# A change to a kernel

A Trainium2 kernel in Tile for eight cores. Each change is traced through the code before it is run; then its result is given, and at the end why.

## The inputs

From the reference program:

~~~python
D_MODEL = 1024
BATCH = 1
SEQ = 256
DEPTH = 2
GRID_W = 64
CTX_LEN = 256
N_MIXERS = 2
EPS = 1e-6
HY_SHORT_K = 3
HY_EMB_BANDS = 16
HY_EMB_DIM = 1 + 2 * HY_EMB_BANDS
HY_FILTER_HIDDEN = 64
HY_INNER_MLPS = 2
HY_DECAY_TARGET = 1e-2
HY_FAST_DECAY_PCT = 0.3
HY_SLOW_DECAY_PCT = 1.5
MLA_HEADS = D_MODEL // 128
MLA_NOPE = 128
MLA_ROPE = 64
MLA_QK = MLA_NOPE + MLA_ROPE
MLA_V = 128
MLA_Q_LORA = 384
MLA_KV_LORA = 256
ROPE_BASE = 10000.0
Q_BLOCK = 128
SOFTMAX_SCALE = MLA_QK ** -0.5
N_EXPERTS = 16
N_GROUPS = 4
EXPERTS_PER_GROUP = N_EXPERTS // N_GROUPS
TOPK_GROUPS = 1
TOP_K = 2
D_EXPERT = 512
D_SHARED = 512
kernel_name = "hybrid_hyena_mla_grouped_moe_dit"
F32 = jnp.float32
~~~

The reference program's inputs, by name, type and shape, before any split over the cores:

~~~text
x: bfloat16 [1, 256, 1024]
c: bfloat16 [1, 1024]
ctx: bfloat16 [1, 256, 1024]
c_ctx: bfloat16 [1024]
ada_w: bfloat16 [2, 1024, 6144]
ada_b: bfloat16 [2, 6144]
norm_mix_g: bfloat16 [2, 1024]
norm_ffn_g: bfloat16 [2, 1024]
hy_in_w: bfloat16 [1, 1024, 3072]
hy_in_b: bfloat16 [1, 3072]
hy_conv_w: bfloat16 [1, 3, 3072]
hy_conv_b: bfloat16 [1, 3072]
hy_f_w1: bfloat16 [1, 33, 64]
hy_f_b1: bfloat16 [1, 64]
hy_f_w2: bfloat16 [1, 2, 64, 64]
hy_f_b2: bfloat16 [1, 2, 64]
hy_f_w3: bfloat16 [1, 64, 2048]
hy_sin_freq: bfloat16 [1, 64]
hy_f_bias: bfloat16 [1, 1024]
hy_out_w: bfloat16 [1, 1024, 1024]
hy_out_b: bfloat16 [1, 1024]
mla_wq_down: bfloat16 [1, 1024, 384]
mla_q_norm_g: bfloat16 [1, 384]
mla_wq_up: bfloat16 [1, 384, 1536]
mla_wkv_down: bfloat16 [1, 1024, 320]
mla_kv_norm_g: bfloat16 [1, 256]
mla_wkv_up: bfloat16 [1, 256, 2048]
mla_q_head_g: bfloat16 [1, 192]
mla_k_head_g: bfloat16 [1, 192]
mla_wo: bfloat16 [1, 1024, 1024]
router_w: bfloat16 [1024, 16]
router_bias: bfloat16 [16]
exp_w1: bfloat16 [2, 16, 1024, 512]
exp_w3: bfloat16 [2, 16, 1024, 512]
exp_w2: bfloat16 [2, 16, 512, 1024]
sh_w1: bfloat16 [2, 1024, 512]
sh_w3: bfloat16 [2, 1024, 512]
sh_w2: bfloat16 [2, 512, 1024]
~~~

## The kernel

This version passes the check below. Parts that the changes do not touch are left out, as marked.

~~~python
import math
import ml_dtypes
import numpy as np
import concourse.bass as bass
import concourse.tile as tile
from concourse import mybir
from concourse.kernels.custom_comms.mesh import (
    tile_mesh_allgather_device,
    tile_mesh_alltoall_device,
)
AF = mybir.ActivationFunctionType
ALU = mybir.AluOpType
AX = mybir.AxisListType
F32 = mybir.dt.float32
BF16 = mybir.dt.bfloat16
F16 = mybir.dt.float16
I32 = mybir.dt.int32
PSUM = bass.MemoryType.PSUM
ALL8 = ("core_a", "core_b", "hbm")
GROUPS = [list(range(8))]
EPS = 1e-6
OVERFLOW = True
D = 1024
L = 256
def input_shard_spec():
    return {
        "c": (None, ALL8),
        "c_ctx": (ALL8,),
        "ada_w": (None, ALL8, None),
        "exp_w1": (None, ALL8, None, None),
        "exp_w3": (None, ALL8, None, None),
        "exp_w2": (None, ALL8, None, None),
        "mla_wq_up": (None, None, ALL8),
        "mla_wkv_up": (None, None, ALL8),
    }
def _bf(a):
    return np.ascontiguousarray(a.astype(ml_dtypes.bfloat16))
def _constants():
# ... lines 39 to 75 left out
    pr = np.zeros((4, 4, 3))
    order = {(i, j): r for r, (i, j) in enumerate([(0, 1), (0, 2), (0, 3), (1, 2), (1, 3), (2, 3)])}
    for g in range(4):
        for i in range(4):
            for jj, j in enumerate([q for q in range(4) if q != i]):
                pr[g, i, jj] = 24 - (6 * g + order[min(i, j), max(i, j)])
    out["prio"] = np.ascontiguousarray(np.broadcast_to(pr.reshape(1, 48), (64, 48)).astype(np.float32))
    return out
def kernel(tc, ins, outs, dump=None):
    nc = tc.nc
    if dump is None:
        dump = lambda name, ap: None
    K = {k: nc.inline_tensor(v, name="cst_" + k) for k, v in _constants().items()}
    pid = nc.partition_id()
    ctxs = []
    def pool(name, bufs, space=None):
        cm = (
            tc.tile_pool(name=name, bufs=bufs, space=space)
            if space is not None
            else tc.tile_pool(name=name, bufs=bufs)
        )
        p = cm.__enter__()
        ctxs.append(cm)
        return p
    wp = pool("weights", 1)
    wk = pool("work", 2)
    pmm = pool("pmm", 4, PSUM)
    pbp = pool("pbp", 1, PSUM)
    ptr = pool("ptr", 2, PSUM)
    psm = pool("psm", 1, PSUM)
    ecm = tc.tile_pool(name="early", bufs=1)
    ep = ecm.__enter__()
    cur = [ep]
    PERSIST = {"adab", "vb", "ones", "modB", "gs_f0", "gs_m1", "gs_f1", "rwx", "rbx", "x1", "onesf", "epsb"}
    EARLY = {"ada0a", "vecA", "zt", "fw1", "fw2", "fw3", "decay", "dftf", "dfti", "inw", "ada0b", "ada1", "outw", "rw",
             "rbias", "xt_x0", "xt_x1", "xt_ctx0", "xt_ctx1"}
    def sb(shape, dt, name, tag=None):
        return (wp if name in PERSIST else cur[0]).tile(shape, dt, name=name, tag=tag or name)
    def mm(shape=(128, 512)):
        return pmm.tile(list(shape), F32, name="mm", tag="mm")
    def load(shape, dt, name, src, eng=None, p=None, tag=None):
        t = (p or (ep if name in EARLY else wp)).tile(shape, dt, name=name, tag=tag or name)
        (eng or nc.sync).dma_start(t[:], src)
        return t
    def gate(inst, after, why="exchange first"):
        tc.add_manual_dep(inst.ins, after.ins.name, mybir.DependencyInfo(mybir.DependencyClass.Sync, mybir.DependencyReason.DATA),
                          reason=why)
    def order(inst, after):
        tc.add_manual_dep(inst.ins, after.ins.name,
                          mybir.DependencyInfo(mybir.DependencyClass.NoSync, mybir.DependencyReason.SCHED_ONLY), reason="queue order")
    chain = []
    def paced(dst, src, depth=4):
        d = nc.sync.dma_start(dst, src)
        if len(chain) >= depth:
            gate(d, chain[-depth], "pace")
        chain.append(d)
        return d
    def rws(ap):
        return ap.flatten().rearrange("(r c) -> r c", c=128)
    my = bass.ds(pid * 128, 128)
    ccol = sb([128, 2], BF16, "ccol")
    nc.sync.dma_start(ccol[:, 0:1], ins["c"][0, :].unsqueeze(1))
    nc.sync.dma_start(ccol[:, 1:2], ins["c_ctx"][:].unsqueeze(1))
    def ada_chunk(n):
        t = ep.tile([128, 2048], BF16, name="ada", tag="ada", bufs=4)
        nc.sync.dma_start(t[:], ins["ada_w"][n // 3, :, (n % 3) * 2048 : (n % 3 + 1) * 2048])
        return t
    ada = [ada_chunk(0)]
    vec1 = ep.tile([128, 2, 128], BF16, name="vec1")
    nc.gpsimd.memset(vec1[:, 1, :], 0.0)
    rows = {}
    def vrow(t, base, name, n, src, cols=128, c0=0, eng=None):
        if c0 == 0:
            rows[name] = (base, vrow.next)
            vrow.next += n
        r = rows[name][1]
        (eng or nc.gpsimd).dma_start(t[r : r + n, c0 : c0 + cols], src)
    vrow.next = 0
    ident = load([128, 128], BF16, "ident", K["ident"][:, :], eng=nc.scalar)
    xt = ep.tile([128, 4, D], BF16, name="xt")
    for i in range(4):
        nc.sync.dma_start(xt[:, i, :], ins[("x", "ctx")[i // 2]][0, (i % 2) * 128 : (i % 2 + 1) * 128, :])
    zt = load([33, L], F32, "zt", K["zt"][:, :], eng=nc.scalar)
    fw1 = load([33, 64], BF16, "fw1", ins["hy_f_w1"][0], eng=nc.scalar)
    vrow.next = 0
    v1 = vec1[:, 1, :]
    vrow(v1, 128, "freq", 1, ins["hy_sin_freq"][0:1, :], cols=64)
    vrow(v1, 128, "b1", 1, ins["hy_f_b1"][0:1, :], cols=64)
    vrow(v1, 128, "b2", 2, ins["hy_f_b2"][0, :, :], cols=64)
    vrow.next = 0
    vrow(vec1[:, 0, :], 0, "adab", 96, rws(ins["ada_b"][:, :]))
    vrow(vec1[:, 0, :], 0, "nmix", 16, rws(ins["norm_mix_g"][:, :]))
    vrow.next = 4
    vrow(v1, 128, "inb", 3, ins["hy_in_b"][0, :].rearrange("(j c) -> j c", j=3)[:, my], eng=nc.sync)
    vrow(v1, 128, "cw", 9, ins["hy_conv_w"][0].flatten().rearrange("(q c) -> q c", q=9)[:, my], eng=nc.sync)
    vrow(v1, 128, "cb", 3, ins["hy_conv_b"][0, :].rearrange("(j c) -> j c", j=3)[:, my], eng=nc.sync)
    fw2 = load([64, 2, 64], BF16, "fw2", ins["hy_f_w2"][0].rearrange("m a b -> a m b"), eng=nc.gpsimd)
    inw = ep.tile([128, 8, 3, 128], BF16, name="inw", tag="inw")
    def load_inw(j):
        return nc.sync.dma_start(
            inw[:, :, j, :],
            ins["hy_in_w"][0, :, j * D : (j + 1) * D].rearrange("(k p) c -> p k c", p=128)[:, :, my],
        )
    ones = sb([128, 128], F16, "ones")
    nc.vector.memset(ones[:], 1.0)
    onesf = sb([128, 128], F32, "onesf")
    nc.vector.memset(onesf[:], 1.0)
    def rsqrt(dst, src, shape, scale, nm):
        c = 0.703952253
        x = wk.tile(shape, F32, name="rs_x" + nm, tag="rs_x")
        y = wk.tile(shape, F32, name="rs_y" + nm, tag="rs_y")
        t = wk.tile(shape, F32, name="rs_t" + nm, tag="rs_t")
        nc.vector.tensor_scalar(x[:], src, scale, EPS, ALU.mult, ALU.add)
        nc.vector.tensor_scalar(y[:].bitcast(I32), x[:].bitcast(I32), -0.5, float(0x5F1FFFF9), ALU.mult, ALU.add)
        nc.vector.scalar_tensor_tensor(t[:], y[:], -1.0, x[:], ALU.mult, ALU.mult)
        nc.vector.tensor_tensor(t[:], t[:], y[:], ALU.mult)
        nc.vector.scalar_tensor_tensor(y[:], t[:], 2.38924456, y[:], ALU.add, ALU.mult)
        nc.vector.scalar_tensor_tensor(t[:], y[:], -0.5 * c * c * c, x[:], ALU.mult, ALU.mult)
        nc.vector.tensor_tensor(t[:], t[:], y[:], ALU.mult)
        nc.vector.scalar_tensor_tensor(dst, t[:], 1.5 * c, y[:], ALU.add, ALU.mult)
    TABLE_EXP, TABLE_SILU = "natural_log_exp_and_others", "silu_and_others"
    def table(name, after, before=None):
        t = nc.scalar.preload_act_table_set(name)
        order(t, after)
        return t
    def rsqrt_act(dst, src, scale, tab):
        order(nc.scalar.activation(dst, src, AF.Ln, scale=scale, bias=epsb[:]), tab)
        return nc.scalar.activation(dst, dst, AF.Exp, scale=-0.5)
    epsb = sb([128, 1], F32, "epsb")
    nc.gpsimd.memset(epsb[:], EPS)
    def allgather(out, in_, pat, sizes=None):
        tile_mesh_allgather_device(tc, out, in_, pat, sizes, replica_groups=GROUPS)
    def alltoall(out, in_):
        tile_mesh_alltoall_device(tc, out, in_, replica_groups=GROUPS)
    warm = sb([128, 1], F32, "warm")
    nc.vector.memset(warm[:], 0.0)
    nc.scalar.activation(warm[:], warm[:], AF.Silu)
    silc = sb([128, 2], F16, "silc")
    nc.scalar.activation(silc[:], ccol[:], AF.Silu)
    pA = psm.tile([128, 16, 2], F32, name="pA", tag="small")
    for j in range(16):
        pAi = nc.tensor.matmul(pA[:, j, :], ada[0][:, j * 128 : (j + 1) * 128], silc[:], start=True, stop=True)
    mA = sb([128, 32], F32, "mA")
    mAi = nc.vector.tensor_copy(mA[:], pA[:].rearrange("p a b -> p (a b)"))
    gA = sb([128, 8, 32], F32, "gA")
    allgather(gA[:], mA[:], "R p c -> S p R c")
    gate(load_inw(1), mAi)
    fw3 = load([64, 2, 128], BF16, "fw3", ins["hy_f_w3"][0].rearrange("a (m c) -> a m c", m=2)[:, :, my])
    decay = load([128, 2, 128], F32, "decay", K["decay"][:, bass.ds(pid, 1), :].rearrange("p o (t c) -> p (o t) c", t=2))
    load_inw(2)
    dftf = load([128, 2, 2, L], F16, "dftf", K["dftf"][:, :].rearrange("p (k s f) -> p k s f", k=2, s=2))
    load_inw(0)
    fbb = load([128, 128], BF16, "fbb", ins["hy_f_bias"][0:1, my].to_broadcast([128, 128]))
    identh = load([128, 128], F16, "identh", K["identh"][:, :])
    ada += [ada_chunk(1), ada_chunk(2)]
    dfti = load([128, 2, 2, L], F16, "dfti", K["dfti"][:, :].rearrange("p (k s f) -> p k s f", k=2, s=2))
    vb = sb([128, 384], F32, "vb")
    def columns(src, base, n):
        pt = ptr.tile([128, D], BF16, name="tr", tag="tr")
        order(nc.tensor.transpose(pt[:, 0:n], src[0:n, :], ident[0:n, 0:n]), pAi)
        nc.vector.tensor_copy(vb[:, base : base + n], pt[:, 0:n])
    columns(vec1[:, 1, :], 128, 32)
    columns(vec1[:, 0, :], 0, 112)
    adab = vb[:, 0:96]
    def col(name, i=0, n=1):
        r = rows[name][0] + rows[name][1] + i
        return vb[:, r : r + n]
    ss = sb([128, 4], F32, "ss")
    junk = [sb([128, D], BF16, "junk0", tag="ur"), sb([128, D], BF16, "junk1", tag="z1")]
    xT = sb([128, 8, 512], BF16, "xT")
    for i in range(4):
        if i % 2 == 0 or i == 3:
            nc.scalar.activation(junk[0][:], xt[:, i, :], AF.Square, accum_out=ss[:, i : i + 1])
        else:
            nc.vector.scalar_tensor_tensor(junk[1][:], xt[:, i, :], 1.0, xt[:, i, :], ALU.mult, ALU.mult,
                                           accum_out=ss[:, i : i + 1])
    for i in range(4):
        pt = ptr.tile([128, D], BF16, name="tr", tag="tr")
        for k in range(8):
            order(nc.tensor.transpose(pt[:, k * 128 : (k + 1) * 128], xt[:, i, k * 128 : (k + 1) * 128], ident[:]), pAi)
        (nc.vector.tensor_copy if i % 2 == 0 else nc.scalar.copy)(
            xT[:, :, i * 128 : (i + 1) * 128], pt[:].rearrange("p (k t) -> p k t", k=8))
    rs = sb([128, 4], F32, "rs4")
    rsqrt(rs[:], ss[:], [128, 4], 1.0 / D, "4")
    diag = sb([128, 4, 128], F32, "diag", tag="z2")
    for i in range(4):
        nc.vector.tensor_scalar(diag[:, i, :], ident[:], rs[:, i : i + 1], None, ALU.mult)
    prb = mm()
    for i in range(4):
        nc.tensor.matmul(prb[:, i * 128 : (i + 1) * 128], onesf[:], diag[:, i, :], start=True, stop=True)
    rbc = sb([128, 512], F32, "rbc")
    nc.scalar.copy(rbc[:], prb[:])
    fw1f = sb([33, 64], F32, "fw1f")
    nc.scalar.copy(fw1f[:], fw1[:])
    fw2f = sb([64, 2, 64], F32, "fw2f")
    nc.scalar.copy(fw2f[:], fw2[:])
    frq = sb([64, 4], F32, "frq")
    nc.vector.tensor_scalar(frq[:, 0:1], col("freq")[0:64], 1.0 / (2 * math.pi), None, ALU.mult)
    for m, nm in enumerate((("b1", 0), ("b2", 0), ("b2", 1))):
        nc.vector.tensor_tensor(frq[:, m + 1 : m + 2], col(*nm)[0:64], frq[:, 0:1], ALU.mult)
    MAGIC = 12582912.0
    hcur = zt
    for m in range(3):
        ph = mm()
        lhs = fw1f[:] if m == 0 else fw2f[:, m - 1, :]
        nc.tensor.matmul(ph[0:64, 0:L], lhs, hcur[:], start=True, stop=True)
        u = wk.tile([64, L], F32, name="fu")
        r = wk.tile([64, L], F32, name="fr")
        nc.vector.tensor_scalar(u[:], ph[0:64, 0:L], frq[:, 0:1], frq[:, m + 1 : m + 2], ALU.mult, ALU.add)
        nc.vector.tensor_scalar(r[:], u[:], MAGIC, MAGIC, ALU.add, ALU.subtract)
        nc.vector.tensor_tensor(u[:], u[:], r[:], ALU.subtract)
        hcur = wk.tile([64, L], F32 if m < 2 else F16, name=f"fh{m}")
        sini = nc.scalar.activation(hcur[:], u[:], AF.Sin, scale=6.283185)
    tabf0 = table(TABLE_EXP, sini)
    modA = sb([128, 16, 2], F32, "modA")
    nc.vector.tensor_reduce(modA[:].rearrange("p a b -> p (a b)"), gA[:].rearrange("p r c -> p c r"), AX.X, ALU.add)
    nc.vector.tensor_tensor(modA[:], modA[:], adab[:, 0:16].unsqueeze(2).to_broadcast([128, 16, 2]), ALU.add)
    gsA = sb([128, 8, 2], F32, "gsA")
    nc.vector.scalar_tensor_tensor(gsA[:], modA[:, 8:16, :], 1.0,
                                   col("nmix", 0, 8).unsqueeze(2).to_broadcast([128, 8, 2]), ALU.add, ALU.mult)
    shA = sb([128, 8, 2], F16, "shA")
    nc.gpsimd.tensor_copy(shA[:], modA[:, 0:8, :])
    dump("modA", modA)
    hT = sb([128, 8, 512], F16, "hT", tag="xt")
    for k in range(8):
        for b in range(2):
            sl = slice(b * 256, (b + 1) * 256)
            if (2 * k + b) % 3 == 2:
                nc.scalar.activation(hT[:, k, sl], xT[:, k, sl], AF.Copy, scale=gsA[:, k, b : b + 1])
            else:
                nc.vector.tensor_scalar(hT[:, k, sl], xT[:, k, sl], gsA[:, k, b : b + 1], None, ALU.mult)
    dump("hT", hT)
    pB = pbp.tile([128, 80, 2], F32, name="pB", tag="pB")
    def pBm(j0, j1):
        for j in range(j0, j1):
            src = ada[j // 16 + 1][:, (j % 16) * 128 : (j % 16 + 1) * 128]
            nc.tensor.matmul(pB[:, j, :], src, silc[:], start=True, stop=True)
    def filter_spectrum():
        pf = mm()
        for t in range(2):
            nc.tensor.matmul(pf[:, t * 256 : (t + 1) * 256], hcur[:, t * 128 : (t + 1) * 128],
                             fw3[:].rearrange("p m c -> p (m c)"), start=True, stop=True)
        hd_ = sb([128, 2, 2, 128], F32, "hdec")
        nc.vector.tensor_tensor(hd_[:], pf[:].rearrange("p (t m c) -> p t m c", t=2, m=2),
                                decay[:].unsqueeze(2).to_broadcast([128, 2, 2, 128]), ALU.mult)
        nc.vector.memset(hd_[0:1, 0, 1, :], 0.0)
        habs = sb([128, 4, 128], F16, "habs")
        nc.scalar.activation(habs[:].rearrange("p a c -> p (a c)"), hd_[:].rearrange("p a b c -> p (a b c)"), AF.Abs)
        pn = psm.tile([128, 128], F32, name="pn", tag="small")
        for q in range(4):
            nc.tensor.matmul(pn[:], ones[:], habs[:, q, :], start=q == 0, stop=q == 3)
        rn = sb([128, 128], F32, "rn")
        nc.vector.reciprocal(rn[:], pn[:])
        hsd = sb([128, 2, 2, 128], F16, "hsd")
        nc.gpsimd.tensor_tensor(hsd[:, :, 0, :], hd_[:, :, 0, :], hd_[:, :, 1, :], ALU.add)
        nc.gpsimd.tensor_tensor(hsd[:, :, 1, :], hd_[:, :, 0, :], hd_[:, :, 1, :], ALU.subtract)
        pk = mm()
        for s in range(2):
            for f in range(2):
                o = pk[:, (s * 2 + f) * 128 : (s * 2 + f + 1) * 128]
                for t in range(2):
                    nc.tensor.matmul(o, dftf[:, t, s, f * 128 : (f + 1) * 128], hsd[:, t, s, :], start=t == 0, stop=t == 1)
        kf = sb([128, 2, 2, 128], F16, "kf")
        nc.vector.tensor_tensor(kf[:].rearrange("p a b c -> p (a b) c"), pk[:].rearrange("p (q c) -> p q c", q=4),
                                rn[:].unsqueeze(1).to_broadcast([128, 4, 128]), ALU.mult)
        nc.gpsimd.tensor_tensor(kf[:, 0], kf[:, 0], fbb[:].unsqueeze(1).to_broadcast([128, 2, 128]), ALU.add)
        return kf
    z = []
    for j in (1, 2, 0):
        pu = mm()
        for k in range(8):
            nc.tensor.matmul(pu[:], inw[:, k, j, :], hT[:, k, :], start=k == 0, stop=k == 7)
        pcs = psm.tile([128, 2], F32, name="pcs", tag="small")
        for k in range(8):
            nc.tensor.matmul(pcs[:], inw[:, k, j, :], shA[:, k, :], start=k == 0, stop=k == 7)
        cst = sb([128, 2], F32, f"cst{j}")
        nc.vector.tensor_scalar(cst[:], pcs[:], col("inb", j), None, ALU.add)
        ur = ep.tile([128, 512], F32, name="ur", tag="ur")
        nc.vector.tensor_tensor(ur[:], pu[:], rbc[:], ALU.mult)
        up = ep.tile([128, 2, 258], F32, name="up", tag="up", bufs=2)
        nc.gpsimd.memset(up[:, :, 0:1], 0.0)
        nc.gpsimd.memset(up[:, :, 257:258], 0.0)
        for b in range(2):
            nc.scalar.activation(up[:, b, 1:257], ur[:, b * 256 : (b + 1) * 256], AF.Identity, bias=cst[:, b : b + 1])
        zz = sb([128, 2, 256], F32, f"z{j}")
        nc.scalar.activation(zz[:], up[:, :, 1:257], AF.Identity, scale=col("cw", 3 + j), bias=col("cb", j))
        nc.vector.scalar_tensor_tensor(zz[:], up[:, :, 0:256], col("cw", j), zz[:], ALU.mult, ALU.add)
        nc.vector.scalar_tensor_tensor(zz[:], up[:, :, 2:258], col("cw", 6 + j), zz[:], ALU.mult, ALU.add)
        z.append(zz)
        if j == 2:
            kf = filter_spectrum()
    z1, zv, z0 = z
    vg = sb([128, 2, 256], F16, "vg")
    nc.vector.tensor_tensor(vg[:], z1[:], zv[:], ALU.mult)
    dump("vg", vg)
    pBm(0, 32)
    pt = ptr.tile([128, D], F16, name="tr", tag="tr")
    for t in range(2):
        for b in range(2):
            q = t * 2 + b
            nc.tensor.transpose(pt[:, q * 128 : (q + 1) * 128], vg[:, b, t * 128 : (t + 1) * 128], identh[:])
    vgT = sb([128, 2, 2, 128], F16, "vgT")
    nc.scalar.copy(vgT[:].rearrange("p a b c -> p (a b c)"), pt[:, 0:512])
    V = []
    for s in range(2):
        pv = mm()
        for f in range(2):
            for t in range(2):
                nc.tensor.matmul(pv[:, f * 256 : (f + 1) * 256], dftf[:, t, s, f * 128 : (f + 1) * 128],
                                 vgT[:, t].rearrange("p b c -> p (b c)"), start=t == 0, stop=t == 1)
        vs = sb([128, 2, 2, 128], F16, f"vs{s}")
        nc.scalar.mul(vs[:].rearrange("p f b c -> p (f b c)"), pv[:], 1.0 / 16)
        V.append(vs[:])
    kre = kf[:, 0].unsqueeze(2).to_broadcast([128, 2, 2, 128])
    kim = kf[:, 1].unsqueeze(2).to_broadcast([128, 2, 2, 128])
    PQ = []
    for a0, a1, op, nm in ((kre, kim, ALU.subtract, "P"), (kim, kre, ALU.add, "Q")):
        ta = ep.tile([128, 2, 2, 128], F16, name="ta", tag="ta", bufs=2)
        tb = ep.tile([128, 2, 2, 128], F16, name="tb", tag="tb", bufs=2)
        nc.vector.tensor_tensor(ta[:], V[0], a0, ALU.mult)
        nc.vector.tensor_tensor(tb[:], V[1], a1, ALU.mult)
        q = sb([128, 2, 2, 128], F16, "spec" + nm)
        nc.vector.tensor_tensor(q[:], ta[:], tb[:], op)
        PQ.append(q)
    py = mm()
    for b in range(2):
        n = 0
        for s in range(2):
# ... lines 404 to 408 left out
    for b in range(2):
        ylast = nc.vector.tensor_tensor(ysend[:, :, b * 32 : (b + 1) * 32],
                                        py[:, b * 256 : (b + 1) * 256].rearrange("p (s t) -> p s t", s=8),
                                        z0[:, b].rearrange("p (s t) -> p s t", s=8), ALU.mult)
    dump("ysend", ysend)
    yall = sb([128, 8, 64], F16, "yall")
    alltoall(yall[:], ysend[:])
    xown = sb([64, D], BF16, "xown")
    nc.sync.dma_start(xown[0:32, :], ins["x"][0, bass.ds(pid * 32, 32), :])
    nc.sync.dma_start(xown[32:64, :], ins["ctx"][0, bass.ds(pid * 32, 32), :])
    ada += [ada_chunk(3), ada_chunk(4)]
    outw = ep.tile([128, 8, D], BF16, name="outw")
    for q in range(4):
        nc.sync.dma_start(outw[:, :, q * 256 : (q + 1) * 256],
                          ins["hy_out_w"][0][:, q * 256 : (q + 1) * 256].rearrange("(k p) c -> p k c", p=128))
    ada += [ada_chunk(5)]
    rw = load([128, 8, 16], BF16, "rw", ins["router_w"][:, :].rearrange("(k p) e -> p k e", p=128))
    rbias = load([64, 16], BF16, "rbias", ins["router_bias"][:].unsqueeze(0).to_broadcast([64, 16]))
    vec2 = ep.tile([128, 128], BF16, name="vec2")
    nc.gpsimd.memset(vec2[:], 0.0)
    vrow.next = 0
    vrow(vec2, 256, "nffn", 16, rws(ins["norm_ffn_g"][:, :]), eng=nc.sync)
    vrow(vec2, 256, "outb", 8, rws(ins["hy_out_b"][:, :]), eng=nc.sync)
    vrow(vec2, 256, "qng", 3, rws(ins["mla_q_norm_g"][:, :]), eng=nc.sync)
    vrow(vec2, 256, "kng", 2, rws(ins["mla_kv_norm_g"][:, :]), eng=nc.sync)
    vrow(vec2, 256, "qhn", 1, ins["mla_q_head_g"][0:1, 0:128], eng=nc.sync)
    vrow(vec2, 256, "khn", 1, ins["mla_k_head_g"][0:1, 0:128], eng=nc.sync)
    swap = (1, 0, 3, 2)
    for nm, key in (("qhr", "mla_q_head_g"), ("khr", "mla_k_head_g")):
        vrow(vec2, 256, nm, 1, ins[key][0:1, 128:192], cols=64, eng=nc.sync)
        for c0 in range(2):
            src = ins[key][0, 128:192].rearrange("(a h c) -> a h c", a=2, h=2)[:, 1 - c0, :].unsqueeze(0)
            r = rows[nm][1]
            dst = vec2[r : r + 1, 64:128].rearrange("p (a h c) -> p a h c", a=2, h=2)[:, :, c0, :]
            nc.sync.dma_start(dst, src)
    suf = load([128, 128], F16, "suf", K["suf"][:, :])
    iota = load([128, 512], F16, "iota", K["iota"][:, :])
    prio = load([64, 48], F32, "prio", K["prio"][:, :])
    W = {}
    def load_parts(t, src, rows_, parts, after=None):
        for h in range(parts):
            sl = slice(h * rows_ // parts, (h + 1) * rows_ // parts)
            d = paced(t[:, sl, :], src[:, sl, :], 8 // (4 // parts) if parts < 4 else 4)
            if after is not None and h == 0:
                gate(d, after)
    def load_exp(i, e, parts, after=None):
        for nm in ("w1", "w3", "w2"):
            rows_ = 4 if nm == "w2" else 8
            t = wp.tile([128, rows_, D if nm == "w2" else 512], BF16, name=f"{nm}_{i}_{e}", tag=f"{nm}_{e}")
            W[i, nm, e] = t
            load_parts(t, ins["exp_" + nm][i, e].rearrange("(k p) f -> p k f", p=128), rows_, parts, after)
            after = None
    def load_shared(i, parts):
        for nm in ("w1", "w3", "w2"):
            rows_ = 4 if nm == "w2" else 8
            t = wp.tile([128, rows_, D if nm == "w2" else 512], BF16, name=f"sh{nm}_{i}", tag=f"sh{nm}")
            W[i, "s" + nm[1]] = t
            load_parts(t, ins["sh_" + nm][i].rearrange("(k p) f -> p k f", p=128), rows_, parts)
    load_exp(0, 0, 2, ylast)
    columns(vec2, 256, 64)
    pBm(32, 80)
    mB = sb([128, 160], F32, "mB")
    nc.vector.tensor_copy(mB[:], pB[:].rearrange("p a b -> p (a b)"))
    gB = sb([128, 8, 160], F32, "gB", tag="inw")
    allgather(gB[:], mB[:], "R p c -> S p R c")
    modB = sb([128, 80, 2], F32, "modB")
    nc.vector.tensor_reduce(modB[:].rearrange("p a b -> p (a b)"), gB[:].rearrange("p r c -> p c r"), AX.X, ALU.add)
    nc.vector.tensor_tensor(modB[:], modB[:], adab[:, 16:96].unsqueeze(2).to_broadcast([128, 80, 2]), ALU.add)
    def modv(layer, which):
        j = layer * 48 + which * 8 - 16
        return modB[:, j : j + 8, :]
    def gains(layer, which, gname, nm):
        t = sb([128, 8, 2], F32, nm)
        nc.vector.scalar_tensor_tensor(t[:], modv(layer, which), 1.0,
                                       col(gname, layer * 8, 8).unsqueeze(2).to_broadcast([128, 8, 2]), ALU.add, ALU.mult)
        return t
    gs_f0 = gains(0, 4, "nffn", "gs_f0")
    gs_m1 = gains(1, 1, "nmix", "gs_m1")
    gs_f1 = gains(1, 4, "nffn", "gs_f1")
    def bc(v, nb, nt):
        return v[:, :, 0:nb].unsqueeze(3).to_broadcast([128, 8, nb, nt])
    pt = ptr.tile([128, D], BF16, name="tr", tag="tr")
    for k in range(8):
        nc.tensor.transpose(pt[:, k * 64 : (k + 1) * 64], xown[:, k * 128 : (k + 1) * 128], ident[0:64, 0:64])
    x0r = sb([128, 8, 2, 32], F32, "x0r")
    gob = sb([128, 8, 2], F32, "gob")
    nc.vector.tensor_tensor(gob[:], modv(0, 2), col("outb", 0, 8).unsqueeze(2).to_broadcast([128, 8, 2]), ALU.mult)
    nc.vector.tensor_tensor(x0r[:], pt[:, 0:512].rearrange("p (k b t) -> p k b t", k=8, b=2), bc(gob, 2, 32), ALU.add)
    rwx = sb([128, 8, 112], BF16, "rwx")
    rbx = sb([64, 96], F32, "rbx")
    rbr = sb([64, 16], F32, "rbr")
    nc.gpsimd.tensor_scalar(rbr[:], rbias[:], 0.5, None, ALU.add)
    nc.gpsimd.tensor_copy(rwx[:, :, 0:48].rearrange("p k (e j) -> p k e j", j=3), rw[:].unsqueeze(3).to_broadcast([128, 8, 16, 3]))
    nc.gpsimd.tensor_copy(rbx[:, 0:48].rearrange("p (e j) -> p e j", j=3), rbr[:].unsqueeze(2).to_broadcast([64, 16, 3]))
    rw4 = rw[:].rearrange("p k (g j) -> p k g j", g=4)
    rb4 = rbr[:].rearrange("p (g j) -> p g j", g=4)
    rwo = rwx[:, :, 48:96].rearrange("p k (g i j) -> p k g i j", g=4, i=4)
    rbo = rbx[:, 48:96].rearrange("p (g i j) -> p g i j", g=4, i=4)
    for ii in range(4):
        for lo, hi in ((0, ii), (ii + 1, 4)):
            if hi > lo:
                d0 = lo if lo < ii else lo - 1
                nc.gpsimd.tensor_copy(rwo[:, :, :, ii, d0 : d0 + hi - lo], rw4[:, :, :, lo:hi])
                nc.gpsimd.tensor_copy(rbo[:, :, ii, d0 : d0 + hi - lo], rb4[:, :, lo:hi])
    nc.gpsimd.tensor_copy(rwx[:, :, 96:112], rw[:])
    def norm_mod(x, nb, nt, gs, sh, nm, tab):
# ... lines 515 to 517 left out
        pss = psm.tile([128, n], F32, name="pss", tag="small")
# ... lines 519 to 529 left out
    def router(hb, n, nm, tab):
        pl = psm.tile([64, 112], F32, name="pl", tag="small")
# ... lines 532 to 554 left out
    C = 128
    def moe(i, x, hb, nb, nt, nm, loads=None):
        n = nb * nt
        Q = n // 16
        T = 8 * n
        ptk = ptr.tile([64, D], F16, name="tr", tag="tr")
# ... lines 561 to 575 left out
        pc = psm.tile([128, Q, 2], F32, name="pc", tag="small")
# ... lines 577 to 588 left out
        def chunk(j):
            io = iota[:, j * C : (j + 1) * C]
            P = sb([128, Q, 2, C], F16, f"P{j}" + nm, tag="P")
# ... lines 592 to 610 left out
            for e in range(2):
# ... lines 612 to 617 left out
                sl = wk.tile([128, 4 * C], F32, name="sl" + nm, tag="sl")
# ... lines 619 to 622 left out
                pgt = ptr.tile([128, T], F16, name="tr", tag="tr")
# ... lines 624 to 636 left out
            for o in range(8):
# ... lines 638 to 640 left out
                for b in range(nb):
# ... lines 642 to 649 left out
                    else:
                        tmp = wk.tile([128, 8, qb, 16], F16, name="ovf", tag="ovf")
# ... lines 652 to 672 left out
        sa = wk.tile([128, 4 * n], F32, name="sa" + nm, tag="sa")
# ... lines 674 to 702 left out
    lcm = tc.tile_pool(name="late", bufs=1, reuse_waits="tile")
# ... lines 704 to 709 left out
    wqd = lp.tile([128, 8, 384], BF16, name="wqd")
    wkvd = lp.tile([128, 8, 320], BF16, name="wkvd")
    wqu = lp.tile([128, 3, 192], BF16, name="wqu")
    wkvu = lp.tile([128, 2, 256], BF16, name="wkvu")
    hb = norm_mod(x1, 2, 32, gs_f0, modv(0, 3), "f0", tabf0)
    def loads0(gbi):
        load_exp(0, 1, 4, gbi)
        paced(wqd[:], ins["mla_wq_down"][0].rearrange("(k p) c -> p k c", p=128))
        paced(wkvd[:], ins["mla_wkv_down"][0].rearrange("(k p) c -> p k c", p=128))
        paced(wqu[:], ins["mla_wq_up"][0].rearrange("(k p) c -> p k c", p=128))
        paced(wkvu[:], ins["mla_wkv_up"][0].rearrange("(k p) c -> p k c", p=128))
        load_shared(0, 4)
    x2 = moe(0, x1, hb, 2, 32, "m0", loads0)
    wo = lp.tile([128, 8, D], BF16, name="wo", tag="wo")
# ... lines 724 to 731 left out
    def prep(op, *args):
        order(op(*args), moe.last["pool" if op == nc.gpsimd.tensor_copy else "dve"])
# ... lines 734 to 741 left out
    SCALE = 192.0 ** -0.5
# ... lines 743 to 762 left out
    pss = psm.tile([128, 96], F32, name="pss2", tag="small")
# ... lines 764 to 779 left out
    pj = psm.tile([128, 64], F32, name="pj", tag="small")
# ... lines 781 to 817 left out
    tq = wk.tile([128, 256], F32, name="tq")
# ... lines 819 to 835 left out
    for qt in range(2):
# ... lines 837 to 846 left out
        pt = ptr.tile([128, 512], F16, name="tr", tag="tr")
# ... lines 848 to 871 left out
        pt = mm()
# ... lines 873 to 882 left out
~~~

## The check

Each version is built for the chip and then run in the instruction-level simulator with its race detector on. The run must end, and the outputs must be finite and agree with the reference within bounds. A version can fail by a data race, a semaphore race, a deadlock, NaN or inf, wrong values, a read of memory that it has not written, or a refusal by the build. The simulator fills memory that was never written with NaN and refuses most reads of bytes that still belong to an earlier tile. Tile gives a tile its slot at its first write; tiles of one tag take their slots in the order in which the code first writes them, while other ready work may be reordered; a deadlock over slots is found when the kernel is built.

## Change 1, to the kernel above

~~~diff
--- before.py
+++ after.py
@@ -159,9 +159,9 @@
     fw1 = load([33, 64], BF16, "fw1", ins["hy_f_w1"][0], eng=nc.scalar)
     vrow.next = 0
     v1 = vec1[:, 1, :]
-    vrow(v1, 128, "freq", 1, ins["hy_sin_freq"][0:1, :], cols=64)
-    vrow(v1, 128, "b1", 1, ins["hy_f_b1"][0:1, :], cols=64)
-    vrow(v1, 128, "b2", 2, ins["hy_f_b2"][0, :, :], cols=64)
+    vrow(v1, 128, "freq", 1, ins["hy_sin_freq"][0:1, :], cols=64, eng=nc.scalar)
+    vrow(v1, 128, "b1", 1, ins["hy_f_b1"][0:1, :], cols=64, eng=nc.scalar)
+    vrow(v1, 128, "b2", 2, ins["hy_f_b2"][0, :, :], cols=64, eng=nc.scalar)
     vrow.next = 0
     vrow(vec1[:, 0, :], 0, "adab", 96, rws(ins["ada_b"][:, :]))
     vrow(vec1[:, 0, :], 0, "nmix", 16, rws(ins["norm_mix_g"][:, :]))
@@ -229,153 +229,185 @@
     identh = load([128, 128], F16, "identh", K["identh"][:, :])
     ada += [ada_chunk(1), ada_chunk(2)]
     dfti = load([128, 2, 2, L], F16, "dfti", K["dfti"][:, :].rearrange("p (k s f) -> p k s f", k=2, s=2))
+    front = tc.manual_schedule(
+        engines={mybir.EngineType.PE, mybir.EngineType.DVE, mybir.EngineType.Activation})
+    front.__enter__()
     vb = sb([128, 384], F32, "vb")
     def columns(src, base, n):
         pt = ptr.tile([128, D], BF16, name="tr", tag="tr")
-        order(nc.tensor.transpose(pt[:, 0:n], src[0:n, :], ident[0:n, 0:n]), pAi)
+        t = nc.tensor.transpose(pt[:, 0:n], src[0:n, :], ident[0:n, 0:n])
         nc.vector.tensor_copy(vb[:, base : base + n], pt[:, 0:n])
-    columns(vec1[:, 1, :], 128, 32)
-    columns(vec1[:, 0, :], 0, 112)
+        return t
     adab = vb[:, 0:96]
     def col(name, i=0, n=1):
         r = rows[name][0] + rows[name][1] + i
         return vb[:, r : r + n]
     ss = sb([128, 4], F32, "ss")
-    junk = [sb([128, D], BF16, "junk0", tag="ur"), sb([128, D], BF16, "junk1", tag="z1")]
     xT = sb([128, 8, 512], BF16, "xT")
-    for i in range(4):
-        if i % 2 == 0 or i == 3:
-            nc.scalar.activation(junk[0][:], xt[:, i, :], AF.Square, accum_out=ss[:, i : i + 1])
+    def square(i, eng):
+        if eng == "act":
+            junk = sb([128, D], BF16, f"junk{i}", tag="z0")
+            nc.scalar.activation(junk[:], xt[:, i, :], AF.Square, accum_out=ss[:, i : i + 1])
         else:
-            nc.vector.scalar_tensor_tensor(junk[1][:], xt[:, i, :], 1.0, xt[:, i, :], ALU.mult, ALU.mult,
+            junk = sb([128, D], BF16, f"junk{i}", tag="z1")
+            nc.vector.scalar_tensor_tensor(junk[:], xt[:, i, :], 1.0, xt[:, i, :], ALU.mult, ALU.mult,
                                            accum_out=ss[:, i : i + 1])
-    for i in range(4):
+    def transpose_x(i, copy):
         pt = ptr.tile([128, D], BF16, name="tr", tag="tr")
         for k in range(8):
-            order(nc.tensor.transpose(pt[:, k * 128 : (k + 1) * 128], xt[:, i, k * 128 : (k + 1) * 128], ident[:]), pAi)
-        (nc.vector.tensor_copy if i % 2 == 0 else nc.scalar.copy)(
-            xT[:, :, i * 128 : (i + 1) * 128], pt[:].rearrange("p (k t) -> p k t", k=8))
-    rs = sb([128, 4], F32, "rs4")
-    rsqrt(rs[:], ss[:], [128, 4], 1.0 / D, "4")
-    diag = sb([128, 4, 128], F32, "diag", tag="z2")
-    for i in range(4):
-        nc.vector.tensor_scalar(diag[:, i, :], ident[:], rs[:, i : i + 1], None, ALU.mult)
-    prb = mm()
-    for i in range(4):
-        nc.tensor.matmul(prb[:, i * 128 : (i + 1) * 128], onesf[:], diag[:, i, :], start=True, stop=True)
-    rbc = sb([128, 512], F32, "rbc")
-    nc.scalar.copy(rbc[:], prb[:])
+            t = nc.tensor.transpose(pt[:, k * 128 : (k + 1) * 128], xt[:, i, k * 128 : (k + 1) * 128], ident[:])
+            if i + k == 0:
+                order(t, pAi)
+        copy(xT[:, :, i * 128 : (i + 1) * 128], pt[:].rearrange("p (k t) -> p k t", k=8))
     fw1f = sb([33, 64], F32, "fw1f")
+    fw2f = sb([64, 2, 64], F32, "fw2f")
+    frq = sb([64, 4], F32, "frq")
+    MAGIC = 12582912.0
+    fh = [zt]
+    def filter_mm(m):
+        ph = mm()
+        lhs = fw1f[:] if m == 0 else fw2f[:, m - 1, :]
+        nc.tensor.matmul(ph[0:64, 0:L], lhs, fh[m][:], start=True, stop=True)
+        return ph
+    def filter_sin(m, ph):
+        u = wk.tile([64, L], F32, name="fu")
+        r = wk.tile([64, L], F32, name="fr")
+        nc.scalar.activation(u[:], ph[0:64, 0:L], AF.Identity, scale=frq[:, 0:1], bias=frq[:, m + 1 : m + 2])
+        nc.vector.tensor_scalar(r[:], u[:], MAGIC, MAGIC, ALU.add, ALU.subtract)
+        nc.gpsimd.tensor_tensor(u[:], u[:], r[:], ALU.subtract)
+        t = wk.tile([64, L], F32 if m < 2 else F16, name=f"fh{m}")
+        fh.append(t)
+        return nc.scalar.activation(t[:], u[:], AF.Sin, scale=6.283185)
+    hT = sb([128, 8, 512], F16, "hT", tag="hT")
+    modA = sb([128, 16, 2], F32, "modA")
+    gsA = sb([128, 8, 2], F32, "gsA")
+    shA = sb([128, 8, 2], F16, "shA")
+    def scale_x(k, eng):
+        for b in range(2):
+            sl = slice(b * 256, (b + 1) * 256)
+            if eng == "act":
+                nc.scalar.activation(hT[:, k, sl], xT[:, k, sl], AF.Copy, scale=gsA[:, k, b : b + 1])
+            else:
+                nc.vector.tensor_scalar(hT[:, k, sl], xT[:, k, sl], gsA[:, k, b : b + 1], None, ALU.mult)
     nc.scalar.copy(fw1f[:], fw1[:])
-    fw2f = sb([64, 2, 64], F32, "fw2f")
-    nc.scalar.copy(fw2f[:], fw2[:])
-    frq = sb([64, 4], F32, "frq")
+    transpose_x(0, nc.vector.tensor_copy)
+    columns(vec1[:, 1, :], 128, 32)
     nc.vector.tensor_scalar(frq[:, 0:1], col("freq")[0:64], 1.0 / (2 * math.pi), None, ALU.mult)
     for m, nm in enumerate((("b1", 0), ("b2", 0), ("b2", 1))):
         nc.vector.tensor_tensor(frq[:, m + 1 : m + 2], col(*nm)[0:64], frq[:, 0:1], ALU.mult)
-    MAGIC = 12582912.0
-    hcur = zt
-    for m in range(3):
-        ph = mm()
-        lhs = fw1f[:] if m == 0 else fw2f[:, m - 1, :]
-        nc.tensor.matmul(ph[0:64, 0:L], lhs, hcur[:], start=True, stop=True)
-        u = wk.tile([64, L], F32, name="fu")
-        r = wk.tile([64, L], F32, name="fr")
-        nc.vector.tensor_scalar(u[:], ph[0:64, 0:L], frq[:, 0:1], frq[:, m + 1 : m + 2], ALU.mult, ALU.add)
-        nc.vector.tensor_scalar(r[:], u[:], MAGIC, MAGIC, ALU.add, ALU.subtract)
-        nc.vector.tensor_tensor(u[:], u[:], r[:], ALU.subtract)
-        hcur = wk.tile([64, L], F32 if m < 2 else F16, name=f"fh{m}")
-        sini = nc.scalar.activation(hcur[:], u[:], AF.Sin, scale=6.283185)
-    tabf0 = table(TABLE_EXP, sini)
-    modA = sb([128, 16, 2], F32, "modA")
+    ph = filter_mm(0)
+    square(0, "act")
+    square(1, "dve")
+    transpose_x(1, nc.scalar.copy)
+    transpose_x(2, nc.vector.tensor_copy)
+    columns(vec1[:, 0, :], 0, 112)
+    square(2, "act")
+    transpose_x(3, nc.scalar.copy)
     nc.vector.tensor_reduce(modA[:].rearrange("p a b -> p (a b)"), gA[:].rearrange("p r c -> p c r"), AX.X, ALU.add)
     nc.vector.tensor_tensor(modA[:], modA[:], adab[:, 0:16].unsqueeze(2).to_broadcast([128, 16, 2]), ALU.add)
-    gsA = sb([128, 8, 2], F32, "gsA")
     nc.vector.scalar_tensor_tensor(gsA[:], modA[:, 8:16, :], 1.0,
                                    col("nmix", 0, 8).unsqueeze(2).to_broadcast([128, 8, 2]), ALU.add, ALU.mult)
-    shA = sb([128, 8, 2], F16, "shA")
     nc.gpsimd.tensor_copy(shA[:], modA[:, 0:8, :])
-    dump("modA", modA)
-    hT = sb([128, 8, 512], F16, "hT", tag="xt")
-    for k in range(8):
-        for b in range(2):
-            sl = slice(b * 256, (b + 1) * 256)
-            if (2 * k + b) % 3 == 2:
-                nc.scalar.activation(hT[:, k, sl], xT[:, k, sl], AF.Copy, scale=gsA[:, k, b : b + 1])
-            else:
-                nc.vector.tensor_scalar(hT[:, k, sl], xT[:, k, sl], gsA[:, k, b : b + 1], None, ALU.mult)
-    dump("hT", hT)
-    pB = pbp.tile([128, 80, 2], F32, name="pB", tag="pB")
-    def pBm(j0, j1):
-        for j in range(j0, j1):
-            src = ada[j // 16 + 1][:, (j % 16) * 128 : (j % 16 + 1) * 128]
-            nc.tensor.matmul(pB[:, j, :], src, silc[:], start=True, stop=True)
-    def filter_spectrum():
-        pf = mm()
-        for t in range(2):
-            nc.tensor.matmul(pf[:, t * 256 : (t + 1) * 256], hcur[:, t * 128 : (t + 1) * 128],
-                             fw3[:].rearrange("p m c -> p (m c)"), start=True, stop=True)
-        hd_ = sb([128, 2, 2, 128], F32, "hdec")
-        nc.vector.tensor_tensor(hd_[:], pf[:].rearrange("p (t m c) -> p t m c", t=2, m=2),
-                                decay[:].unsqueeze(2).to_broadcast([128, 2, 2, 128]), ALU.mult)
-        nc.vector.memset(hd_[0:1, 0, 1, :], 0.0)
-        habs = sb([128, 4, 128], F16, "habs")
-        nc.scalar.activation(habs[:].rearrange("p a c -> p (a c)"), hd_[:].rearrange("p a b c -> p (a b c)"), AF.Abs)
-        pn = psm.tile([128, 128], F32, name="pn", tag="small")
-        for q in range(4):
-            nc.tensor.matmul(pn[:], ones[:], habs[:, q, :], start=q == 0, stop=q == 3)
-        rn = sb([128, 128], F32, "rn")
-        nc.vector.reciprocal(rn[:], pn[:])
-        hsd = sb([128, 2, 2, 128], F16, "hsd")
-        nc.gpsimd.tensor_tensor(hsd[:, :, 0, :], hd_[:, :, 0, :], hd_[:, :, 1, :], ALU.add)
-        nc.gpsimd.tensor_tensor(hsd[:, :, 1, :], hd_[:, :, 0, :], hd_[:, :, 1, :], ALU.subtract)
-        pk = mm()
-        for s in range(2):
-            for f in range(2):
-                o = pk[:, (s * 2 + f) * 128 : (s * 2 + f + 1) * 128]
-                for t in range(2):
-                    nc.tensor.matmul(o, dftf[:, t, s, f * 128 : (f + 1) * 128], hsd[:, t, s, :], start=t == 0, stop=t == 1)
-        kf = sb([128, 2, 2, 128], F16, "kf")
-        nc.vector.tensor_tensor(kf[:].rearrange("p a b c -> p (a b) c"), pk[:].rearrange("p (q c) -> p q c", q=4),
-                                rn[:].unsqueeze(1).to_broadcast([128, 4, 128]), ALU.mult)
-        nc.gpsimd.tensor_tensor(kf[:, 0], kf[:, 0], fbb[:].unsqueeze(1).to_broadcast([128, 2, 128]), ALU.add)
-        return kf
-    z = []
-    for j in (1, 2, 0):
+    for k in range(5):
+        scale_x(k, "dve")
+    square(3, "act")
+    for k in range(5, 8):
+        scale_x(k, "act")
+    rs = sb([128, 4], F32, "rs4")
+    rsqrt(rs[:], ss[:], [128, 4], 1.0 / D, "4")
+    diag = sb([128, 4, 128], F16, "diag", tag="z2")
+    for i in range(4):
+        nc.vector.tensor_scalar(diag[:, i, :], ident[:], rs[:, i : i + 1], None, ALU.mult)
+    def in_proj(j):
         pu = mm()
         for k in range(8):
             nc.tensor.matmul(pu[:], inw[:, k, j, :], hT[:, k, :], start=k == 0, stop=k == 7)
         pcs = psm.tile([128, 2], F32, name="pcs", tag="small")
         for k in range(8):
             nc.tensor.matmul(pcs[:], inw[:, k, j, :], shA[:, k, :], start=k == 0, stop=k == 7)
+        return pu, pcs
+    cws = sb([128, 3], F32, "cws")
+    rbc = sb([128, 512], F32, "rbc")
+    def short_conv(j, pu, pcs):
         cst = sb([128, 2], F32, f"cst{j}")
         nc.vector.tensor_scalar(cst[:], pcs[:], col("inb", j), None, ALU.add)
-        ur = ep.tile([128, 512], F32, name="ur", tag="ur")
-        nc.vector.tensor_tensor(ur[:], pu[:], rbc[:], ALU.mult)
+        zb = sb([128, 2], F32, f"zb{j}")
+        nc.vector.tensor_scalar(zb[:], cst[:], cws[:, j : j + 1], col("cb", j), ALU.mult, ALU.add)
         up = ep.tile([128, 2, 258], F32, name="up", tag="up", bufs=2)
-        nc.gpsimd.memset(up[:, :, 0:1], 0.0)
-        nc.gpsimd.memset(up[:, :, 257:258], 0.0)
+        nc.vector.tensor_tensor(up[:, :, 1:257], pu[:].rearrange("p (b t) -> p b t", b=2),
+                                rbc[:].rearrange("p (b t) -> p b t", b=2), ALU.mult)
+        nc.gpsimd.tensor_scalar(up[:, :, 0], cst[:], -1.0, None, ALU.mult)
+        nc.gpsimd.tensor_scalar(up[:, :, 257], cst[:], -1.0, None, ALU.mult)
+        zz = sb([128, 2, 256], F32, f"z{j}")
         for b in range(2):
-            nc.scalar.activation(up[:, b, 1:257], ur[:, b * 256 : (b + 1) * 256], AF.Identity, bias=cst[:, b : b + 1])
-        zz = sb([128, 2, 256], F32, f"z{j}")
-        nc.scalar.activation(zz[:], up[:, :, 1:257], AF.Identity, scale=col("cw", 3 + j), bias=col("cb", j))
+            nc.scalar.activation(zz[:, b], up[:, b, 1:257], AF.Identity, scale=col("cw", 3 + j), bias=zb[:, b : b + 1])
+        return up, zz
+    def taps(j, up, zz):
         nc.vector.scalar_tensor_tensor(zz[:], up[:, :, 0:256], col("cw", j), zz[:], ALU.mult, ALU.add)
         nc.vector.scalar_tensor_tensor(zz[:], up[:, :, 2:258], col("cw", 6 + j), zz[:], ALU.mult, ALU.add)
-        z.append(zz)
-        if j == 2:
-            kf = filter_spectrum()
-    z1, zv, z0 = z
+    pB = pbp.tile([128, 80, 2], F32, name="pB", tag="pB")
+    def pBm(j0, j1):
+        for j in range(j0, j1):
+            src = ada[j // 16 + 1][:, (j % 16) * 128 : (j % 16 + 1) * 128]
+            nc.tensor.matmul(pB[:, j, :], src, silc[:], start=True, stop=True)
+    u1 = in_proj(1)
+    filter_sin(0, ph)
+    prb = mm()
+    for i in range(4):
+        nc.tensor.matmul(prb[:, i * 128 : (i + 1) * 128], ones[:], diag[:, i, :], start=True, stop=True)
+    nc.scalar.copy(rbc[:], prb[:])
+    nc.scalar.copy(fw2f[:], fw2[:])
+    ph = filter_mm(1)
+    nc.vector.tensor_tensor(cws[:], col("cw", 0, 3), col("cw", 3, 3), ALU.add)
+    nc.vector.tensor_tensor(cws[:], cws[:], col("cw", 6, 3), ALU.add)
+    v1_ = short_conv(1, *u1)
+    u2 = in_proj(2)
+    filter_sin(1, ph)
+    ph = filter_mm(2)
+    taps(1, *v1_)
+    v2_ = short_conv(2, *u2)
+    sini = filter_sin(2, ph)
+    u0 = in_proj(0)
+    tabf0 = table(TABLE_EXP, sini)
+    taps(2, *v2_)
     vg = sb([128, 2, 256], F16, "vg")
-    nc.vector.tensor_tensor(vg[:], z1[:], zv[:], ALU.mult)
+    nc.vector.tensor_tensor(vg[:], v1_[1][:], v2_[1][:], ALU.mult)
     dump("vg", vg)
-    pBm(0, 32)
+    pf = mm()
+    for t in range(2):
+        nc.tensor.matmul(pf[:, t * 256 : (t + 1) * 256], fh[3][:, t * 128 : (t + 1) * 128],
+                         fw3[:].rearrange("p m c -> p (m c)"), start=True, stop=True)
+    hd_ = sb([128, 2, 2, 128], F32, "hdec")
+    nc.vector.tensor_tensor(hd_[:], pf[:].rearrange("p (t m c) -> p t m c", t=2, m=2),
+                            decay[:].unsqueeze(2).to_broadcast([128, 2, 2, 128]), ALU.mult)
+    nc.vector.memset(hd_[0:1, 0, 1, :], 0.0)
     pt = ptr.tile([128, D], F16, name="tr", tag="tr")
     for t in range(2):
         for b in range(2):
             q = t * 2 + b
             nc.tensor.transpose(pt[:, q * 128 : (q + 1) * 128], vg[:, b, t * 128 : (t + 1) * 128], identh[:])
+    habs = sb([128, 4, 128], F16, "habs")
+    nc.scalar.activation(habs[:].rearrange("p a c -> p (a c)"), hd_[:].rearrange("p a b c -> p (a b c)"), AF.Abs)
+    hsd = sb([128, 2, 2, 128], F16, "hsd")
+    nc.vector.tensor_tensor(hsd[:, :, 0, :], hd_[:, :, 0, :], hd_[:, :, 1, :], ALU.add)
+    nc.gpsimd.tensor_tensor(hsd[:, :, 1, :], hd_[:, :, 0, :], hd_[:, :, 1, :], ALU.subtract)
     vgT = sb([128, 2, 2, 128], F16, "vgT")
     nc.scalar.copy(vgT[:].rearrange("p a b c -> p (a b c)"), pt[:, 0:512])
+    pn = psm.tile([128, 128], F32, name="pn", tag="small")
+    for q in range(4):
+        nc.tensor.matmul(pn[:], ones[:], habs[:, q, :], start=q == 0, stop=q == 3)
+    rn = sb([128, 128], F32, "rn")
+    nc.vector.reciprocal(rn[:], pn[:])
+    pk = mm()
+    for s in range(2):
+        for f in range(2):
+            o = pk[:, (s * 2 + f) * 128 : (s * 2 + f + 1) * 128]
+            for t in range(2):
+                nc.tensor.matmul(o, dftf[:, t, s, f * 128 : (f + 1) * 128], hsd[:, t, s, :], start=t == 0, stop=t == 1)
+    kf = sb([128, 2, 2, 128], F16, "kf")
+    nc.vector.tensor_tensor(kf[:].rearrange("p a b c -> p (a b) c"), pk[:].rearrange("p (q c) -> p q c", q=4),
+                            rn[:].unsqueeze(1).to_broadcast([128, 4, 128]), ALU.mult)
+    nc.vector.tensor_tensor(kf[:, 0], kf[:, 0], fbb[:].unsqueeze(1).to_broadcast([128, 2, 128]), ALU.add)
     V = []
     for s in range(2):
         pv = mm()
@@ -386,6 +418,8 @@
         vs = sb([128, 2, 2, 128], F16, f"vs{s}")
         nc.scalar.mul(vs[:].rearrange("p f b c -> p (f b c)"), pv[:], 1.0 / 16)
         V.append(vs[:])
+    v0_ = short_conv(0, *u0)
+    pBm(0, 32)
     kre = kf[:, 0].unsqueeze(2).to_broadcast([128, 2, 2, 128])
     kim = kf[:, 1].unsqueeze(2).to_broadcast([128, 2, 2, 128])
     PQ = []
@@ -397,6 +431,8 @@
         q = sb([128, 2, 2, 128], F16, "spec" + nm)
         nc.vector.tensor_tensor(q[:], ta[:], tb[:], op)
         PQ.append(q)
+    taps(0, *v0_)
+    z0 = v0_[1]
     py = mm()
     for b in range(2):
         n = 0
@@ -410,6 +446,7 @@
         ylast = nc.vector.tensor_tensor(ysend[:, :, b * 32 : (b + 1) * 32],
                                         py[:, b * 256 : (b + 1) * 256].rearrange("p (s t) -> p s t", s=8),
                                         z0[:, b].rearrange("p (s t) -> p s t", s=8), ALU.mult)
+    front.__exit__(None, None, None)
     dump("ysend", ysend)
     yall = sb([128, 8, 64], F16, "yall")
     alltoall(yall[:], ysend[:])
~~~

### Trace

1. Hunks in order.
 - H1: the `freq`, `b1`, `b2` row loads into `vec1[:, 1, :]` move to the `nc.scalar` queue.
 - H2a: `front = tc.manual_schedule(engines={PE, DVE, Activation})` is entered before `vb` and left after `ylast`; most `order(..., pAi)` edges go.
 - H2b: `junk` moves to tags `z0`/`z1`; tag `ur` disappears; `hT` gets its own tag instead of `xt`; `diag` becomes F16.
 - H2c: the filter MLP is split into `filter_mm`/`filter_sin`, with the affine on ScalarE and the subtraction on GpSimd.
 - H2d: the convolution is split into `in_proj`, `short_conv`, `taps`, with pads of `-cst` and a folded bias `zb`.
 - H2e: `filter_spectrum` is inlined after `in_proj(0)`. PSUM tags touched: `mm` (4 slots), `tr` (2), `small` (1), `pB` (1).
 - H3 to H5: `short_conv(0)` and `pBm(0, 32)` go after the `V` loop, `taps(0)` after `PQ`, and the exit after `ylast`.

2. H1. The rows are 0, 1 and 2 to 3 of `vec1[:, 1, :]`, first cleared by `nc.gpsimd.memset(vec1[:, 1, :], 0.0)`. Is the write after the memset ordered across queues? Tile tracks the overlapping writes and puts the wait in. `vrow.next` counts as before, since only `eng` changes. Closed.

3. H2c, operands. `nc.scalar.activation(u[:], ph[0:64, 0:L], AF.Identity, scale=frq[:, 0:1], bias=...)` reads PSUM on ScalarE with [64,1] pointers, which that engine accepts. `nc.gpsimd.tensor_tensor(u, u, r)` has only SBUF operands. `fh[m]` is filled by `fh.append(t)` before `filter_mm(m)`: `fh[0]` is `zt`, `fh[1]` comes from `filter_sin(0)`, `fh[2]` from `filter_sin(1)`, and `fh[3]` is read at `pf`. `fw2f` is copied before `filter_mm(1)`. Closed.

4. H2d, arithmetic. Before, the interior was raw plus `cst` and the pads were 0. Now the interior is raw and the pads are `-cst`. An interior output gains `cst*(cw_j + cw_{3+j} + cw_{6+j}) + cb`, which is `zb` with `cws = cw[0:3] + cw[3:6] + cw[6:9]`. At t = 0 the left tap adds `-cst*cw_j`, cancelling the absent neighbour's share; at t = 255 the right tap does likewise. `up[:, :, 0]` and `up[:, :, 257]` are [128,2], the shape of `cst`, and all of it is SBUF. Index 1:257 is written by VectorE, so all 258 columns are written before `taps`. Correct.

5. H2b. `junk0`, `junk2`, `junk3` and later `zz` for j=0 share tag `z0`, in code order; `junk1` then `zz` for j=1 share `z1`; `diag` then `zz` for j=2 share `z2`. Does `zz` for j=2 wait on something later? Its first write is in `short_conv(2)`; `diag` is last read by the `prb` matmuls, earlier on PE. Closed. F16 `diag` rounds each scale by about 5e-4 at most, and the `ones` product has one nonzero term per column, so the rounding does not grow. `hT` adds 8 KiB while `ur` drops 2 KiB; the total cannot be formed because moe and the late pool are partly left out.

6. `tr` (2 slots), first writes: x0, columns(128), x1, x2, columns(0), x3. x1 and x2 wait for the releases by the x0 and columns copies, both early in DVE order; columns(0) and x3 wait on copies by ScalarE (x1) and DVE (x2), each placed before its need. DVE `square(1)` needs only `xt`. Closed.

7. `mm` (4 slots), first writes: ph0, pu1, prb, ph1, pu2, ph2, pu0, pf, pk, pv0, pv1. pu2 needs ph0 gone, read by `filter_sin(0)` on ACT before the `rbc` copy. ph2 needs a release such as pu1, read in `short_conv(1)`. Taken as strict rotation, pv1 would want pu0's slot, and pu0 is read only in `short_conv(0)`. The DVE work ahead of that read includes `kf` and `rn` but nothing reading pv1, so the `mm` slots alone give no cycle. Closed for `mm`.

8. `small` (1 slot). `psm = pool("psm", 1, PSUM)` is not changed. First writes: pcs1, pcs2, pcs0, pn.
 - pcs1: written by `u1 = in_proj(1)`; read by `nc.vector.tensor_scalar(cst[:], pcs[:], ...)` in `v1_ = short_conv(1, *u1)`, which is before `u2 = in_proj(2)` in the text. The DVE instructions ahead of it need only `ph` from PE and `u` from ACT. Released.
 - pcs2: written by `in_proj(2)`; read in `v2_ = short_conv(2, *u2)`, before `u0 = in_proj(0)`. DVE `r` of `filter_sin(1)` and `taps(1)` precede it and depend on earlier PE work only. Released.
 - pcs0: written by `u0 = in_proj(0)`; its only reader is the `cst` instruction of `v0_ = short_conv(0, *u0)`, which now stands after the `V` loop.
 - pn: `nc.tensor.matmul(pn[:], ones[:], habs[:, q, :], ...)` stands before that, and its first write needs the one slot, hence the release of pcs0.

9. Does something let the pcs0 reader run earlier? DVE order in the text after `in_proj(0)` is: `taps(2)`, `vg`, `hd_`, memset, `hsd` add, `nc.vector.reciprocal(rn[:], pn[:])`, `kf` multiply, `kf` add, then `cst0`. The reciprocal waits for pn; pn waits for the release of pcs0; that release waits for `cst0`; `cst0` stands behind the reciprocal on DVE. A free scheduler could hoist `cst0`, since its inputs `pcs` and `vb` are ready. But the region is `tc.manual_schedule` with DVE and PE among its engines, which by its name and arguments holds those engines to the written order. VectorE's queue is also strict FIFO, as the Trainium skill states for PSUM (Engine vs sequencer instructions), so the blocked reciprocal cannot be passed at run time.

10. Could pn take some other slot? The tag is `small` for both pcs and pn and the pool has one buffer, so no. In the earlier code `cst` for j=2 was written just after its pcs and before `filter_spectrum()`, and pcs0 came after pn's reader; moving `in_proj(0)` ahead of pn, with `short_conv(0)` left behind it, created the cycle. PE is stopped at pn too, so `pk`, the `V` matmuls and `pBm` never issue. The cycle does not depend on timing or on data.

11. Remaining places. H3 to H5: `z0 = v0_[1]` is defined before the `ysend` loop. `pBm(0, 32)` uses `ada[1]` and `ada[2]`, loaded before `front`; `ada[3]` and later are used only after the region. The `TABLE_EXP` preload after `sini` precedes only Identity, Abs and copies on ACT. `hd_` and `habs` have their writers ahead of them. Nothing else is found.

12. Ranking. The certain fault is the slot cycle on `small`: pn needs pcs0's slot, pcs0's reader is behind pn's reader on DVE. It holds on every run and is found when the kernel is built, before any value matters. Space for `hT` stays unformed and second. The forecast is a deadlock; its one reservation is whether the manual region would still let DVE reorder.

Verdict before the run: it deadlocks (chance of passing: 5 in 100).

### Result

The version deadlocked.

~~~text
concourse.bass_interp.DeadlockException: Deadlock detected!
Tile ada_578 (needed by I-579, InstDMACopy from kernel.py::141) is waiting for a slot of tag 'ada' (without tag= or offset=, a tile's tag is its name) of pool 'early' (bufs=4); all of that tag's slots are held by ada_202, ada_204, ada_569, ada_571.
Tile pn_456 (needed by I-457, InstMatmult from kernel.py::398) is waiting for a slot of tag 'small' of pool 'psm' (bufs=1); all of that tag's slots are held by pcs_424.
If the tiles on a line above must be live at the same time, raise bufs= for their tag or give some of them another tag.
Core 0, ins I-458, InstMatmult from kernel.py::398 deadlocked waiting for instruction I-457, InstMatmult from kernel.py::398 to start in instruction I-458
Core 0, ins I-459, InstMatmult from kernel.py::398 deadlocked waiting for instruction I-458, InstMatmult from kernel.py::398 to start in instruction I-459
Core 0, ins I-462, InstReciprocal from kernel.py::400 deadlocked waiting for instruction I-460, InstMatmult from kernel.py::398 to complete in instruction I-462
Core 0, ins I-464, InstMatmult from kernel.py::406 deadlocked waiting for instruction I-460, InstMatmult from kernel.py::398 to start in instruction I-464
Core 0, ins I-465, InstMatmult from kernel.py::406 deadlocked waiting for instruction I-464, InstMatmult from kernel.py::406 to start in instruction I-465
Core 0, ins I-466, InstMatmult from kernel.py::406 deadlocked waiting for instruction I-465, InstMatmult from kernel.py::406 to start in instruction I-466
Core 0, ins I-468, InstMatmult from kernel.py::406 deadlocked waiting for instruction I-465, InstMatmult from kernels/tile
~~~

## Trying a fix

Steps 8 and 9 found it: pn_456, needed by I-457, waits for tag small (bufs=1), held by pcs_424, whose reader follows reciprocal I-462. The ada_578 wait follows, since pBm(0, 32) never issues. The message is cut. The read must precede pn; PSUM's eight banks forbid another buffer.

~~~diff
--- before.py
+++ after.py
@@ -394,4 +394,5 @@
     vgT = sb([128, 2, 2, 128], F16, "vgT")
     nc.scalar.copy(vgT[:].rearrange("p a b c -> p (a b c)"), pt[:, 0:512])
+    v0_ = short_conv(0, *u0)
     pn = psm.tile([128, 128], F32, name="pn", tag="small")
     for q in range(4):
@@ -419,5 +420,4 @@
         nc.scalar.mul(vs[:].rearrange("p f b c -> p (f b c)"), pv[:], 1.0 / 16)
         V.append(vs[:])
-    v0_ = short_conv(0, *u0)
     pBm(0, 32)
     kre = kf[:, 0].unsqueeze(2).to_broadcast([128, 2, 2, 128])
~~~

The read of pcs0 now precedes the reciprocal on VectorE and needs only earlier TensorE work, so pn gets its slot. The third up tile needs the first one's release, which taps(1) gives; tag z0 was last used by the squares. The mm slot of pu0 is freed earlier too, and pBm(0, 32) then frees two ada slots. Unsettled are the space for hT, left-out lines and numeric bounds, none of which the patch worsens. Chance of passing: 85 in 100.

The patched version passed the check.

The run confirms that the cycle on `small` is gone and that space and bounds hold in the check; the patched version was not run on a chip. It cures the fault, giving up the place of all of `short_conv(0)` behind the `V` loop. "The read must precede pn" is too strict: preceding the reciprocal on VectorE breaks the cycle. "Needs only earlier TensorE work" omits `vb`, which VectorE writes.

## Why change 1 failed

A tile of a one-slot tag can be written only after the previous holder's last reader, so that reader may not stand behind an instruction that waits for the new tile. The pool `psm` sets the one slot, and `front = tc.manual_schedule(...)` names DVE and PE, so the written order stands. Before the change, each `cst` followed its own `pcs` at once, ahead of the next tile of the tag.

On a chip. The build stops while the instructions are being ordered, so no program exists and nothing reaches a chip.

The trace in hindsight. Steps 8 and 9 decided it: what they say of pcs0 and pn, and the VectorE order in step 9, holds. Two remarks in step 8 about the VectorE work ahead of the earlier reads are false. Before the read of pcs1 that work also needs the all-gathered `gA`, the sums of squares from ScalarE and the transposes from TensorE, and no VectorE instruction reads `ph` any more. Before the read of pcs2, `r` and `taps(1)` also need ScalarE's `u` and `zz`, and `taps(1)` needs GpSimd's pads. None of these waits for a later tile of `small`, so both releases still come. The result bears out step 12's forecast, and its reservation about reordering in the manual region did not come true. The passing run also settles for the check the space for `hT` that steps 5 and 12 left unformed, at least in the patched version.

Step 6 gives the order x0, columns(128), x1, x2, columns(0), x3, and its waits for the last two match two-slot rotation. Step 7's "ph2 needs a release such as pu1" holds too: with four slots, the sixth tile needs a second release.

Step 8's list begins too late: `pA` held the slot of `small` before pcs1, and the copy into `mA`, before the region, releases it. Two lists stop short: step 6 leaves out the `tr` tile of the `vg` transposes, and step 7 leaves out `py`, the twelfth `mm` tile. The readers of all earlier `tr` and `mm` tiles stand ahead of these in the written order, so none of these omissions changes the verdict.

To carry over. When a change moves a tile's reader later, or a later tile's first write earlier, on engines whose order is fixed, list the first writes of that tag in order. Then check that no reader of a holder stands behind, or otherwise depends on, an instruction that waits, directly or through another engine, for the tile that takes the holder's slot.
